# A change to a kernel

A Trainium2 kernel in Tile. Each change is traced through the code before it is run; then its result is given, and at the end why.

## The inputs

From the reference program:

~~~python
D_MODEL = 1024
BATCH = 1
SEQ = 1024
DEPTH = 2
CTX_LEN = 256
GRID_W = 64
N_EVEN = (DEPTH + 1) // 2
N_ODD = DEPTH // 2
NORM_EPS = 1e-6
F32 = jnp.float32
LRU_WIDTH = D_MODEL
LRU_HEADS = 8
LRU_HEAD_DIM = LRU_WIDTH // LRU_HEADS
LRU_CONV = 4
LRU_C = 8.0
S5_WIDTH = D_MODEL // 2
S5_GROUP = 16
S5_GROUPS = S5_WIDTH // S5_GROUP
S5_STATE = 64
S5_DT_MIN = 1e-3
S5_DT_MAX = 1e-1
EVEN_SPLITS = (LRU_WIDTH, 2 * LRU_WIDTH, 2 * LRU_WIDTH + S5_WIDTH)
EVEN_IN = 2 * LRU_WIDTH + 2 * S5_WIDTH
EVEN_MIX = LRU_WIDTH + S5_WIDTH
MLA_HEADS = 8
MLA_Q_RANK = 384
MLA_KV_RANK = 256
MLA_NOPE = 128
MLA_ROPE = 64
MLA_V = 128
MLA_WIDTH = MLA_HEADS * MLA_V
MLA_SPLITS = (MLA_Q_RANK, MLA_Q_RANK + MLA_KV_RANK, MLA_Q_RANK + MLA_KV_RANK + MLA_ROPE)
MLA_IN = MLA_Q_RANK + MLA_KV_RANK + MLA_ROPE + MLA_WIDTH
MLA_SCALE = 1.0 / math.sqrt(MLA_NOPE + MLA_ROPE)
ROPE_AXIS = MLA_ROPE // 2
ROPE_BASE = 10000.0
Q_BLOCK = 128
kernel_name = 'hybrid_rglru_s5_mla_prefix_dit'
~~~

The reference program's inputs, by name, type and shape:

~~~text
x: float32 [1, 1024, 1024]
c: float32 [1, 1024]
ctx: float32 [1, 256, 1024]
c_ctx: float32 [1024]
norm_g: float32 [2, 1024]
mod_w: float32 [2, 1024, 3072]
mod_b: float32 [2, 3072]
ev_w_in: float32 [1, 1024, 3072]
lru_conv_w: float32 [1, 4, 1024]
lru_conv_b: float32 [1, 1024]
lru_wr: float32 [1, 2, 8, 128, 128]
lru_br: float32 [1, 2, 1024]
lru_wi: float32 [1, 2, 8, 128, 128]
lru_bi: float32 [1, 2, 1024]
lru_lam: float32 [1, 2, 1024]
s5_lam_re: float32 [1, 2, 32, 64]
s5_lam_im: float32 [1, 2, 32, 64]
s5_log_dt: float32 [1, 2, 32, 64]
s5_b_re: float32 [1, 2, 32, 64, 16]
s5_b_im: float32 [1, 2, 32, 64, 16]
s5_c_re: float32 [1, 2, 32, 16, 64]
s5_c_im: float32 [1, 2, 32, 16, 64]
s5_d: float32 [1, 32, 16]
s5_glu_w: float32 [1, 512, 512]
s5_glu_b: float32 [1, 512]
ev_w_out: float32 [1, 1536, 1024]
mla_w_in: float32 [1, 1024, 1728]
mla_q_norm: float32 [1, 384]
mla_w_uq: float32 [1, 384, 1536]
mla_kv_norm: float32 [1, 256]
mla_w_ukv: float32 [1, 256, 2048]
mla_w_out: float32 [1, 1024, 1024]
final_g: float32 [1024]
~~~

## The kernel

This version passes the check below. Parts that the changes do not touch are left out, as marked.

~~~python
import math
from contextlib import ExitStack
import numpy as np
import concourse.bass as bass
import concourse.tile as tile
from concourse import mybir
F32 = mybir.dt.float32
F32R = mybir.dt.float32r
AF = mybir.ActivationFunctionType
ALU = mybir.AluOpType
PSUM = bass.MemoryType.PSUM
DRAM = bass.MemoryType.DRAM
NCTX, NLAT, NT = 256, 1024, 1280
BLK = ((0, 256), (256, 512), (768, 512))
SEG = ((0, 256, 1), (256, 1024, 0))
CH, NCH = 8, 160
EXT = NCH + 32
MAGIC = 1.5 * 2.0 ** 23
TWO_PI = float(np.float32(6.283185))
ONE_PI = TWO_PI / 2
# ... lines 21 to 26 left out
def shape_constants():
# ... lines 28 to 35 left out
    kpow = np.stack([ang, mag], 1).astype(np.float32)
    c = np.arange(NCH)[None, :]
    tau = np.where(d == 0, c, np.where(c < 32, 31 - c, 191 - c)).astype(np.float32)
    dmask = np.zeros((4, 2, 16, 16), np.float32)
# ... lines 40 to 42 left out
    row = (t // 64).astype(np.float32)[:, None] * inv
# ... lines 44 to 50 left out
    return {
        "ident": ident, "sel": np.tile(np.eye(32, 2, dtype=np.float32), (4, 1)), "kpow": kpow, "tau": tau,
# ... lines 53 to 117 left out
class Kernel:
    def __init__(self, ctx, tc, t):
        self.tc, self.nc, self.t = tc, tc.nc, t
        self.const = ctx.enter_context(tc.tile_pool(name="const", bufs=1))
        self.dram = ctx.enter_context(tc.tile_pool(name="dram", bufs=1, space=DRAM))
# ... lines 123 to 126 left out
    def pool(self, name, side="left"):
        return self.tc.alloc_tile_pool(name=name, bufs=1, side=side, reuse_waits="tile")
    def tl(self, pool, shape, tag, bufs, dtype=F32):
        self.n += 1
        return pool.tile(shape, dtype, name=f"{tag}_{self.n}", tag=tag, bufs=bufs)
    def big(self, shape=(128, NT), dtype=F32, name="b"):
        self.n += 1
        return self.slots.tile(list(shape), dtype, name=f"{name}_{self.n}", tag="big", bufs=11)
    def far(self, shape=(128, NT), dtype=F32, name="f"):
        self.n += 1
        return self.rslots.tile(list(shape), dtype, name=f"{name}_{self.n}", tag="far", bufs=16)
# ... lines 138 to 141 left out
        return self.extra.tile(list(shape), dtype, name=f"{name}_{self.n}", tag="more", bufs=7)
    def bslot(self, shape=(128, NT), dtype=F32, name="s"):
        self.n += 1
        return self.bp.tile(list(shape), dtype, name=f"{name}_{self.n}", tag="b", bufs=8)
    def bank(self, shape, tag, bufs):
        n = math.prod(shape[1:])
        p = self.tl(self.ps, [128, 512], tag, bufs)[:, 0:n]
        if len(shape) == 2:
            return p
        names = "abc"[:len(shape) - 1]
        return p.rearrange(f"p ({' '.join(names)}) -> p {' '.join(names)}", **dict(zip(names, shape[1:])))
    def split(self, raw, pool, tag, bufs, shape):
        nc = self.nc
        self.n += 1
        hi = pool.tile(shape, F32R, name=f"{tag}_hi_{self.n}", tag=tag + "h", bufs=bufs)
        nc.scalar.copy(hi, raw)
        lo = pool.tile(shape, F32R, name=f"{tag}_lo_{self.n}", tag=tag + "l", bufs=bufs)
        nc.vector.tensor_sub(lo, raw, hi.bitcast(F32))
        return hi, lo
    def weights(self, src, k, n=128):
        return self.weight_parts(self.raw_weights(src, k, n))
    def raw_weights(self, src, k, n=128):
        self.n += 1
        raw = self.wp.tile([128, k, n], F32, name=f"wraw_{self.n}", tag="wraw", bufs=1)
        self.nc.sync.dma_start(raw, src)
        return raw
    def weight_parts(self, raw):
        return self.split(raw, self.wp, "w", 2, list(raw.shape))
# ... lines 170 to 173 left out
    def mm3(self, out, w, x, start, stop):
        mm = self.nc.tensor.matmul
        mm(out, w[0], x[0], start=start, stop=False)
        mm(out, w[0], x[1], start=False, stop=False)
        mm(out, w[1], x[0], start=False, stop=stop)
# ... lines 179 to 184 left out
    def load_const(self, *names):
        nc, t = self.nc, self.t
        for name in names:
            a = self.const.tile(list(t[name].shape), F32, name=f"c_{name}", tag=f"c_{name}")
            nc.sync.dma_start(a, t[name])
            setattr(self, name, a)
    def set_const(self):
        nc, c = self.nc, self.const
        self.ones = c.tile([128, 128], F32, name="ones")
        nc.vector.memset(self.ones, 1.0)
        self.ones_r = c.tile([128, 128], F32R, name="ones_r")
        nc.vector.tensor_copy(self.ones_r, self.ones)
        self.eps = c.tile([128, 1], F32, name="eps")
        nc.vector.memset(self.eps, EPS)
        self.anew = c.tile([128, EXT], F32, name="anew")
        nc.vector.memset(self.anew, 1.0)
        nc.vector.memset(self.anew[0:64, 0:1], 0.0)
        nc.vector.memset(self.anew[64:128, EXT - 1:EXT], 0.0)
        self.half_pi = c.tile([128, 1], F32, name="half_pi")
        nc.vector.memset(self.half_pi, math.pi / 2)
        self.cs = c.tile([128, 8, 32], F32, name="cs")
        nc.vector.memset(self.cs, 0.0)
        nc.scalar.activation(self.cs[:, :, 0:2], self.cT, AF.Silu)
        self.gneg = c.tile([128, 29], F32, name="gneg")
        nc.vector.tensor_scalar(self.gneg, self.gains[:, 0:29], -1.0, None, ALU.mult)
        self.mod = {}
        for layer, part in ((0, 0), (0, 1), (0, 2), (1, 0), (1, 1), (1, 2)):
            self.mod[layer, part] = c.tile([128, 2, 8], F32, name=f"mod{layer}{part}")
    def mod_load(self, runs, alloc):
        nc, t = self.nc, self.t
        tiles = []
        for j in range(4):
            m = alloc([128, 2, 512], name="mw")
            c0 = 0
            for layer, part, k0, nk in runs:
                a = part * 1024 + 128 * k0
                nc.sync.dma_start(m[:, :, c0:c0 + 128 * nk],
                                  t["mod_w"][layer, 256 * j:256 * j + 256, a:a + 128 * nk].rearrange("(a p) c -> p a c", a=2))
                c0 += 128 * nk
            tiles.append(m)
        return tiles
    def mod_unit(self, *a):
        for _ in self.mod_steps(*a):
            pass
    def mod_steps(self, runs, tiles, alloc, tag="s5", bufs=2):
        nc = self.nc
        pm = self.bank([128, 512], tag, bufs)
        for kt in range(8):
            g = 32 * (kt % 4)
            nc.tensor.matmul(pm[g:g + 32, :], self.cs[:, kt, :], tiles[kt // 2][:, kt % 2], start=(kt < 4), stop=(kt >= 4))
        row = alloc([128, 512], name="mrow")
        nc.vector.tensor_copy(row, pm)
        yield
        pt = self.bank([128, 4, 2], tag, bufs)
        for cc in range(4):
            nc.tensor.matmul(pt[:, cc], row[:, 128 * cc:128 * cc + 128], self.sel, start=True, stop=True)
        c0 = 0
        for layer, part, k0, nk in runs:
            for i in range(2):
                nc.vector.tensor_add(self.mod[layer, part][:, i, k0:k0 + nk], pt[:, c0:c0 + nk, i],
                                     self.mod_b[:, layer, part, k0:k0 + nk])
            c0 += nk
    def norm_scale(self, layer, k0, nk):
        sc = self.mod[layer, 1]
        g = self.gneg[:, 8 * layer + k0:8 * layer + k0 + nk]
        for i in range(2):
            self.nc.vector.scalar_tensor_tensor(sc[:, i, k0:k0 + nk], sc[:, i, k0:k0 + nk], 1.0, g, ALU.add, ALU.mult)
    def neg_rstd(self, banks, r, n):
        nc = self.nc
        for ps, s, z in banks:
            nc.scalar.activation(r[:, s:s + z], ps, AF.Ln, bias=self.eps, scale=1.0 / n)
        for ps, s, z in banks:
            e = r[:, s:s + z]
            t = self.row((128, z))
            nc.scalar.activation(e, e, AF.Exp, scale=-0.5)
            nc.scalar.activation(t, e, AF.Square, scale=math.sqrt(0.5 / n))
            nc.vector.scalar_tensor_tensor(t, ps, n * EPS, t, ALU.add, ALU.mult)
            nc.vector.scalar_tensor_tensor(e, t, -1.5, e, ALU.add, ALU.mult)
        return r
    def column_sums(self, acc, n=NT, tag="g", bufs=3):
        blocks = BLK if n == NT else [(s, min(512, n - s)) for s in range(0, n, 512)]
        banks = []
        for s, z in blocks:
            p = self.bank([128, z], tag, bufs)
            self.nc.tensor.matmul(p, self.ones, acc[:, s:s + z], start=True, stop=True)
            banks.append((p, s, z))
        return banks
    def token_rstd(self, accs, n, chans, tag="g", bufs=3):
        nc = self.nc
        nb = n // 128
        ps = self.bank([128, nb], tag, bufs)
        for j in range(nb):
            for i, acc in enumerate(accs):
                nc.tensor.matmul(ps[:, j:j + 1], acc[:, 128 * j:128 * j + 128], self.ones[:, 0:1],
                                 start=i == 0, stop=i == len(accs) - 1)
        return self.rstd_of(ps, chans), n
    def rstd_of(self, ps, chans):
        nc = self.nc
        nb = ps.shape[1]
        m = self.tl(self.const, [128, 3, 10], "rstd", 2)
        e, t, h = (m[:, i, 0:nb] for i in range(3))
        nc.scalar.activation(e, ps, AF.Sqrt, bias=self.eps, scale=1.0 / chans)
        nc.vector.tensor_scalar(h, ps, 0.5 / chans, 0.5 * EPS, ALU.mult, ALU.add)
        nc.vector.reciprocal(e, e)
        nc.vector.tensor_mul(t, e, e)
        nc.vector.tensor_mul(t, t, h)
        nc.vector.scalar_tensor_tensor(e, t, -1.5, e, ALU.add, ALU.mult)
        return e
    def spread(self, rstd, tag="g", bufs=3):
        e, n = rstd
        banks = []
        for s, z in BLK if n == NT else [(s, min(512, n - s)) for s in range(0, n, 512)]:
            p = self.bank([128, z], tag, bufs)
            for a in range(0, z, 128):
                j = (s + a) // 128
                self.nc.tensor.matmul(p[:, a:a + 128], e[:, j:j + 1].to_broadcast([128, 128]), self.ident, start=True, stop=True)
            banks.append((p, s, z))
        return banks
# ... lines 303 to 319 stand in the diff
        ts(n_, th, INV_2PI, MAGIC, ALU.mult, ALU.add)
        ts(n_, n_, -MAGIC, None, ALU.add)
        stt(u, n_, -C1, th, ALU.mult, ALU.add)
        stt(u, n_, -C2, u, ALU.mult, ALU.add)
        stt(u, n_, -C3, u, ALU.mult, ALU.add)
        ts(u, u, INV_2PI, None, ALU.mult)
# ... lines 326 to 352 stand in the diff
        nc.vector.reciprocal(den, den)
# ... lines 354 to 364 stand in the diff
        nc.vector.memset(bb[:, :, 32], 0.0)
        vx = lambda *shape: self.tl(sp, [128, *shape], "vx", 4)
        b_r, b_i = vx(32, 16), vx(32, 16)
        for k, b in enumerate((b_r, b_i)):
            nc.sync.dma_start(b, t["s5bc"][:, k])
        f_r, f_i = bc(fr, 16), bc(fi, 16)
        for k, (p, q, op) in enumerate(((b_r, b_i, ALU.subtract), (b_i, b_r, ALU.add))):
            y1, y2 = vx(32, 16), vx(32, 16)
            tt(y1, f_r, p, ALU.mult)
            tt(y2, f_i, q, ALU.mult)
            tt(bb[:, k, 0:32], y1, y2, op)
        return Pre, Pim, bb, ccp
    def s5_phases(self):
        nc = self.nc
        self.phdr = self.dram.tile([16, 128, 3, 2, NCH], F32, name="phdr")
        for q in range(4):
            v, n, m = (self.big([128, 8, NCH], name=a) for a in ("phase", "cosine", "negsin"))
            turn = self.s5_u8[:, 8 * q:8 * q + 8].unsqueeze(2).to_broadcast([128, 8, NCH])
            nc.vector.tensor_tensor(v, turn, self.tau.unsqueeze(1).to_broadcast([128, 8, NCH]), ALU.mult)
            nc.vector.tensor_scalar(n, v, MAGIC, -MAGIC, ALU.add, ALU.add)
            nc.vector.tensor_sub(v, v, n)
            yield
            nc.scalar.activation(n, v, AF.Abs)
            nc.scalar.activation(m, v, AF.Sin, scale=-TWO_PI)
            nc.scalar.activation(v, v, AF.Sin, scale=TWO_PI)
            nc.scalar.activation(n, n, AF.Sin, scale=-TWO_PI, bias=self.half_pi)
            for i, a in enumerate((n, v, m)):
                nc.gpsimd.dma_start(self.phdr[4 * q:4 * q + 4, :, i].rearrange("b p g c -> p b (g c)"),
                                  a.rearrange("p (b g) c -> p b (g c)", b=4))
            yield
    def s5_weights(self, Pre, Pim, bb, ccp):
        nc, sp = self.nc, self.sp
        tt, stt = nc.vector.tensor_tensor, nc.vector.scalar_tensor_tensor
        scr = self.s5scr = self.dram.tile([16, 128, 4, 2, 128], F32, name="s5scr")
        seq = self.s5seq = self.dram.tile([32, 16, 256], F32, name="s5seq")
        vx = lambda *shape: self.tl(sp, [128, *shape], "vx", 4)
        b4 = lambda a, m: a.unsqueeze(2).to_broadcast([128, 4, m, 16])
        p4 = lambda a: a.unsqueeze(3).to_broadcast([128, 4, a.shape[2], 16])
        for Q in range(8):
            gs = slice(4 * Q, 4 * Q + 4)
            if Q % 4 == 0:
                Kt = self.tl(sp, [128, 4, 144], "s5K", 1)
                pads = []
                for k in range(2):
                    p = self.tl(sp, [128, 16, 32], "pad", 2)
                    nc.gpsimd.memset(p, 0.0)
                    hg = slice(4 * Q, 4 * Q + 16)
                    nc.vector.tensor_copy(p[0:64, :, 0:16], bb[0:64, k, hg])
                    nc.vector.tensor_copy(p[64:128, :, 16:32], bb[64:128, k, hg])
                    pads.append(p)
            Vs = []
            for k in range(2):
                V, x = vx(4, 8, 16), vx(4, 8, 16)
                pr, pi = p4(Pre[:, gs, 0:8]), p4(Pim[:, gs, 0:8])
                tt(x, pi, b4(bb[:, 1 - k, gs], 8), ALU.mult)
                tt(V, pr, b4(bb[:, k, gs], 8), ALU.mult)
                Vs.append((V, x))
                yield
            for k, (V, x) in enumerate(Vs):
                tt(V, V, x, ALU.subtract if k == 0 else ALU.add)
                pt = self.bank([128, 4, 128], "s5", 2)
                for g in range(4):
                    nc.tensor.transpose(pt[:, g], V[:, g].rearrange("p j h -> p (j h)"), self.ident)
                st = self.tl(sp, [128, 4, 128], "st", 2)
                nc.scalar.copy(st, pt)
                self.stores.append((scr[2 * Q:2 * Q + 2, :, k].rearrange("b p g n -> p b g n"),
                                    st.rearrange("p (b g) n -> p b g n", b=2)))
                yield
            Cs = []
            for k in range(2):
                C, x = vx(4, 9, 16), vx(4, 9, 16)
                pr, pi = p4(Pre[:, gs, 8:17]), p4(Pim[:, gs, 8:17])
                tt(x, pi, b4(ccp[:, 1 - k, gs], 9), ALU.mult)
                tt(C, pr, b4(ccp[:, k, gs], 9), ALU.mult)
                Cs.append((C, x))
                yield
            for k, (C, x) in enumerate(Cs):
                if k == 0:
                    tt(C, C, x, ALU.subtract)
                else:
                    stt(C, C, -1.0, x, ALU.mult, ALU.subtract)
                for b in range(2):
                    self.stores.append((scr[2 * Q + b, :, 2 + k],
                                        C[:, 2 * b:2 * b + 2, 1:9].rearrange("p g m h -> p g (m h)")))
                yield
            Cs = [C for C, _ in Cs]
            pk = self.bank([128, 144], "s5", 2)
# ... lines 452 to 454 left out
                for k in range(2):
                    C = Cs[k][:, g4].rearrange("p m h -> p (m h)")
                    nc.tensor.matmul(o[:, 16:144], pads[k][:, g % 16], C[:, 16:144], start=(k == 0), stop=(k == 1))
                for k in range(2):
                    both = bb[:, k, g:g + 2].rearrange("p g h -> p (g h)")
                    nc.tensor.matmul(o[:, 0:16], both, Cs[k][:, g4, 0], start=(k == 0), stop=(k == 1))
            nc.scalar.copy(Kt[:, Q % 4], pk)
            stt(Kt[:, Q % 4, 0:16], self.dmask, self.s5d[:, Q:Q + 1], Kt[:, Q % 4, 0:16], ALU.mult, ALU.add)
            if Q % 4 == 3:
                dst = seq[4 * Q - 12:4 * Q + 4].rearrange("(q g) h n -> g h q n", g=4)
                for g4 in range(4):
                    a = 32 * g4
                    self.stores.append((dst[g4, :, :, 128:256], Kt[a:a + 16, :, 0:128]))
                    self.stores.append((dst[g4, :, :, 0:128], Kt[a + 16:a + 32, :, 16:144]))
            yield
    def start(self, outs):
        nc, t = self.nc, self.t
        mp = self.pool("mod0")
        mw = lambda shape, name: self.tl(mp, shape, name, 6)
        unit = lambda part, u: ((0, part, 4 * u, 4),)
        xt, xp, self.n0 = [], [], []
        def load_x(n):
            for kt in range(len(xt), len(xt) + n):
                x = self.big([128, NT], name="xT")
                nc.sync.dma_start(x, t["xT"][kt])
                xt.append(x)
        def raw(nt, alloc=None):
            if not alloc:
                return self.raw_weights(t["w_in"][nt], 8)
# ... lines 484 to 509 stand in the diff
            if kt:
                nc.vector.tensor_add(acc, acc, sq)
        def normed(kt):
            x = xt[kt]
            for s, z, i in SEG:
                e = slice(s, s + z)
                nc.vector.scalar_tensor_tensor(x[:, e], x[:, e], sc[:, i, kt:kt + 1], rs[:, e], ALU.mult, ALU.mult)
        def n_parts(kt):
            x = xt[kt]
            hi, lo = self.far(dtype=F32R, name="n0hi"), self.far(dtype=F32R, name="n0lo")
            for s, z, i in SEG:
                e = slice(s, s + z)
                b = sh[:, i, kt:kt + 1]
                nc.scalar.activation(hi[:, e], x[:, e], AF.Identity, bias=b)
# ... lines 524 to 533 stand in the diff
            for kt in range(8):
# ... lines 535 to 576 stand in the diff
            next(steps, None)
            self.norm_scale(0, 4, 4)
            m.append(self.mod_load(unit(0, 1), mw))
            next(run)
# ... lines 581 to 694 stand in the diff
    def w_in(self, nts, evacs=()):
        ws = [self.weights(self.t["w_in"][nt], 8) for nt in nts]
        ps = [[self.bank([128, z], tag, 3) for _, z in BLK] for tag, _ in zip(("mm", "g"), nts)]
        def part(w, p, b, kt):
            s, z = BLK[b]
            self.mm3(p[b], (w[0][:, kt], w[1][:, kt]), tuple(a[:, s:s + z] for a in self.n0[kt]), kt == 0, kt == 7)
        if len(nts) == 1:
            for b in range(3):
                for kt in range(8):
                    part(ws[0], ps[0], b, kt)
        else:
            for kt in range(8):
                for w, p in zip(ws, ps):
                    for b in range(3):
                        part(w, p, b, kt)
        for evac, p in zip(evacs, ps):
            for b, (s, z) in enumerate(BLK):
                evac(p[b], s, z)
        return ps
    def fill(self, n=1):
        for _ in range(n):
            if self.fillers:
                self.raw_in(*self.fillers.pop(0))
    def raw_in(self, nt, out):
        nc = self.nc
        self.w_in((nt,), (self.raw_evac(out),))
    def raw_evac(self, out):
        def evac(p, s, z):
            o = self.row((128, z))
            self.nc.scalar.copy(o, p)
            self.nc.sync.dma_start(out[:, s:s + z], o)
        return evac
    def lru_prep(self):
        nc = self.nc
        lam = self.lru[:, :, 5:7]
        sp = self.big([128, 4, 8, 2], name="lrusp")
        e, s, s2, q = (sp[:, i] for i in range(4))
        tt, ts, stt = nc.vector.tensor_tensor, nc.vector.tensor_scalar, nc.vector.scalar_tensor_tensor
        nc.scalar.activation(e, lam, AF.Abs)
        nc.scalar.activation(e, e, AF.Exp, scale=-1.0)
        ts(s, e, 2.0, None, ALU.add)
        nc.vector.reciprocal(s, s)
        tt(s, s, e, ALU.mult)
        tt(s2, s, s, ALU.mult)
        ts(q, s2, 1.0 / 17, 1.0 / 15, ALU.mult, ALU.add)
        for k in (13, 11, 9, 7, 5, 3, 1):
            tt(q, q, s2, ALU.mult)
            ts(q, q, 1.0 / k, None, ALU.add)
        tt(q, q, s, ALU.mult)
        ts(e, lam, -1.0, 0.0, ALU.mult, ALU.max)
        stt(q, q, 2.0, e, ALU.mult, ALU.add)
        self.lru_s = self.const.tile([128, 2, 8, 2], F32, name="lrus")
        ts(self.lru_s[:, 0], q, -8.0, None, ALU.mult)
        ts(self.lru_s[:, 1], q, 4.0, None, ALU.mult)
# ... lines 749 to 751 left out
    def conv_in(self, h, p, b):
        s, z = BLK[b]
        if b == 0:
            self.xa[h], self.us[h] = self.big(name="xa"), [self.big(name="u")]
        self.nc.scalar.copy(self.xa[h][:, s:s + z], p)
        self.nc.scalar.activation(self.us[h][0][:, s:s + z], p, AF.Identity, bias=self.lru[:, h, 4:5], scale=self.lru[:, h, 2:3])
    def conv_tap(self, h, i):
        k, d = ((0, -2), (1, -1), (3, 1))[i]
        x, u = self.xa[h], self.us[h][0]
        for s, z, _ in SEG:
            a, b = s + max(0, -d), s + z - max(0, d)
            self.nc.vector.scalar_tensor_tensor(u[:, a:b], x[:, a + d:b + d], self.lru[:, h, k:k + 1], u[:, a:b], ALU.mult, ALU.add)
    def conv_parts(self, h):
        del self.xa[h]
        self.us[h] += self.split_big(self.us[h][0])
    def convolve(self, h, banks):
        for b, p in enumerate(banks):
            self.conv_in(h, p, b)
        for i in range(3):
            self.conv_tap(h, i)
        self.conv_parts(h)
    def s5t(self, shape, tag, bufs=1):
        return self.tl(self.sp, shape, tag, bufs)
    def recurrences(self, steps):
        nc = self.nc
        stt, scan, tt, ts = (nc.vector.scalar_tensor_tensor, nc.vector.tensor_tensor_scan, nc.vector.tensor_tensor,
                             nc.vector.tensor_scalar)
        rv = lambda v, s, z: v[:, s:s + z][:, ::-1]
        class Head:
            def __init__(x, h):
                x.h, x.r, x.i, x.a, x.raw, x.gw = h, {}, {}, {}, {}, {}
            def U(x, d):
                x.raw[d] = self.tl(self.gp, [128, 2, 128], "gwraw", 2)
                nc.sync.dma_start(x.raw[d], self.t["gate_w"][x.h, :, 2 * d:2 * d + 2])
            def V(x, d):
                x.gw[d] = self.split(x.raw.pop(d), self.gp, "gw", 2, [128, 2, 128])
            def G(x, d, q):
                o = (x.i if q else x.r)[d] = self.big(name="ri"[q])
                hi, lo = self.us[x.h][1:]
# ... lines 791 to 825 left out
            def O(x):
                lo = self.big([128, NT], F32R, name="lo")
# ... lines 828 to 894 left out
        tiles = [("gate", *gates.pop(0))]
# ... lines 896 to 900 left out
        class Tiles:
            n, b, n_raw = 0, 0, 1
            raws, ws, ps = [], [self.first], {}
            def load(x):
                if x.n_raw < len(tiles):
                    kind, i, _ = tiles[x.n_raw]
                    src, k = {"glu": (t["glu_w"], 4), "out": (t["w_out"], 6)}.get(kind, (t["w_in"], 8))
                    src = src[i // 2, :, 6 * (i % 2):6 * (i % 2) + 6] if kind == "out" else src[i]
# ... lines 909 to 914 left out
            def P(x):
# ... lines 916 to 922 left out
                src = {"glu": lambda: x.y, "out": lambda: self.mix[6 * (i % 2):6 * (i % 2) + 6]}.get(kind, lambda: self.n0)()
# ... lines 924 to 950 left out
            def X(x, i):
# ... lines 952 to 988 left out
        def run(w, n):
# ... lines 990 to 1018 left out
    def split_big(self, m, width=NT, alloc=None):
        nc, alloc = self.nc, alloc or self.big
        hi = alloc([128, width], F32R, name="hi")
        nc.scalar.copy(hi, m)
        lo = alloc([128, width], F32R, name="lo")
        nc.vector.tensor_sub(lo, m, hi.bitcast(F32))
        return hi, lo
    def layer0(self):
# ... lines 1027 to 1032 left out
        self.slots = self.pool("L")
        self.wp = self.pool("wp", "right")
        self.rslots = self.pool("n0", "right")
        urows = lambda d, i: d[128 * i:128 * i + 128]
        steps = self.start([urows(self.udr, i) for i in range(4)])
# ... lines 1038 to 1062 left out
    def out0(self, stream):
# ... lines 1064 to 1069 left out
        self.xrs, self.x1 = {}, {}
        load_xr(0)
        for dt in range(8):
            if dt < 6:
                mw = self.mod_load(runs[dt], self.big)
            if dt == 7:
                self.x1 = {i: self.load_x1(i) for i in range(3)}
            for i in range(6):
# ... lines 1078 to 1082 left out
                if i == 3 and dt < 6:
                    unit = self.mod_steps(runs[dt], mw, self.row)
# ... lines 1085 to 1091 left out
    def norm1(self):
# ... lines 1093 to 1095 left out
        for dt in range(8):
            al = self.far if dt < 6 else self.big
            hi = al([128, NT + 2], F32R, name="n1hi")
            lo = al([128, NT + 2], F32R, name="n1lo")
# ... lines 1100 to 1102 left out
            for s, z, i in ((0, 256, 1), (258, NLAT, 0)):
                e = slice(s, s + z)
                xs = x[:, 0:256] if i else x[:, 256:]
                sc = self.mod[1, 1][:, i, dt:dt + 1]
# ... lines 1107 to 1109 left out
    def proj1(self, nt, lat, spread=False, alloc=None):
# ... lines 1111 to 1114 left out
        bias = self.wp.tile([128, 2], F32, name=f"bias{nt}", tag="bias", bufs=4)
        off = NCTX if lat else 0
        if lat:
            blocks = [(256 + 342 * i, 342) for i in range(3)]
        else:
            blocks = [(0, 258), (258, 512), (770, 512)]
        ps = [self.bank([128, z], "mm", 3) for _, z in blocks]
# ... lines 1122 to 1125 left out
        for b, kt in order:
# ... lines 1127 to 1137 left out
    def low_rank(self, nts, lat, alloc=None):
# ... lines 1139 to 1142 left out
        for m, nt in enumerate(nts):
            o, bias = self.proj1(nt, lat, alloc=alloc)
# ... lines 1145 to 1147 left out
            if m == 0:
                acc = self.big([128, n], name="acc")
# ... lines 1150 to 1155 left out
    def normed(self, os, sums, n, g0, alloc):
        nc = self.nc
        r = self.neg_rstd(sums, self.big([128, n], name="rq"), 128 * len(os))
        res = []
        for m, o in enumerate(os):
            nc.vector.scalar_tensor_tensor(o, o, self.gneg[:, g0 + m:g0 + m + 1], r, ALU.mult, ALU.mult)
            res.append(self.split_big(o, n, alloc))
        return res
# ... lines 1164 to 1176 left out
    def layer1(self):
# ... lines 1178 to 1181 left out
        kr, bias = self.proj1(0, False, True)
# ... lines 1183 to 1200 left out
    def gate1(self, h):
        g, bias = self.proj1(6 + h, True)
        self.nc.scalar.activation(g, g, AF.Silu, bias=bias[:, 1:2])
# ... lines 1204 to 1240 left out
    def load_q(self, h):
        nc = self.nc
        halves = [slice(c, c + NLAT // 2) for c in (0, NLAT // 2)]
        raw = self.qraw()
# ... lines 1245 to 1249 left out
        yield [lambda e=e: part(e) for e in halves]
# ... lines 1251 to 1259 left out
        yield [lambda e=e: part_r(e) for e in halves]
# ... lines 1261 to 1264 left out
        return sg, self.big([128, NLAT], name="oh")
# ... lines 1266 to 1287 left out
    def attention(self):
# ... lines 1289 to 1293 left out
        mm = nc.tensor.matmul
        def products(u, e, d, s, z):
            h, p_ = u
            k, q, qr, _, _ = st[h]
            c0 = 256 * p_ + 128 * e
            qs, ks = slice(c0, c0 + 128), slice(s, s + z)
            mm(d, q[0][:, qs], k[0][:, ks], start=True, stop=False)
            mm(d, q[0][:, qs], k[1][:, ks], start=False, stop=False)
            mm(d, q[1][:, qs], k[0][:, ks], start=False, stop=False)
            mm(d, qr[:, qs], self.kr[0][:, ks], start=False, stop=False)
            mm(d, qr[:, qs], self.kr[1][:, ks], start=False, stop=True)
        class Unit:
# ... lines 1306 to 1322 left out
            def E(x, e):
                sm = x.sm[e]
# ... lines 1325 to 1330 left out
            def N(x, e):
                sm = x.sm[e]
# ... lines 1333 to 1360 left out
            def Z(x):
                h, p = x.u
                _, _, _, sg, o = st[h]
# ... lines 1364 to 1370 left out
        with self.tc.manual_schedule():
# ... lines 1372 to 1375 left out
            raw = {}
            def split(n):
                w[n] = self.weight_parts(raw.pop(n))
            made = {}
            for n in range(len(units) + 2):
# ... lines 1381 to 1383 left out
                if h < 7:
                    if p == 0:
# ... lines 1386 to 1388 left out
                        pair = h // 2 + 1
# ... lines 1390 to 1424 left out
        self.os, self.x2, self.acc2, self.wo, self.last_sq = {}, {}, {}, {}, ()
# ... lines 1426 to 1444 left out
    def load_wo(self, j):
        b, dt = divmod(j, 8)
        if j % 2:
            raw = self.qraw().rearrange("p (k n) -> p k n", n=128)
            self.nc.sync.dma_start(raw, self.t["w_o"][dt])
        else:
            raw = self.raw_weights(self.t["w_o"][dt], 8)
# ... lines 1452 to 1454 left out
    def wo_steps(self, j):
        nc = self.nc
        def part(i):
            if i == 0:
                if j % 4 < 2:
                    parts = (self.tl(self.wp, [128, 8, 128], n, 2, F32R) for n in ("wh", "wl"))
# ... lines 1461 to 1477 left out
        def products(k0):
            if not p:
                p.append(self.bank([128, z], "S", 4))
            w = self.wo[j]
            for kt in range(k0, k0 + 2):
                self.mm3(p[0], (w[0][:, kt], w[1][:, kt]), tuple(self.os[b, kt][:, i, e] for i in range(2)), kt == 0, kt == 7)
            if k0 == 6:
                x = self.x2[j][:, e]
                nc.vector.scalar_tensor_tensor(x, p[0], self.mod[1, 2][:, 0, dt:dt + 1], x, ALU.mult, ALU.add)
                if dt == 0:
                    self.acc2[b] = self.tl(self.at1, [128, 512], "v", 20)
                    nc.scalar.activation(self.acc2[b][:, e], x, AF.Square)
                else:
                    sq = self.tl(self.at2, [128, z], "ph", 3)
                    nc.scalar.activation(sq, x, AF.Square)
                    if j == 15 and e.start:
                        self.last_sq = (sq,)
                    else:
                        nc.vector.tensor_add(self.acc2[b][:, e], self.acc2[b][:, e], sq)
# ... lines 1497 to 1499 left out
        (r, _, _), = self.spread(rstd, "pv", 1)
# ... lines 1501 to 1510 left out
        half, parts = slice(0, 512), (slice(0, 256), slice(256, 512))
# ... lines 1512 to 1551 left out
def program(tc, t, upto=None):
    with ExitStack() as ctx:
        k = Kernel(ctx, tc, t)
        for phase in ((k.layer0, k.layer1), (k.attention, k.release)):
            with tc.tile_pool(name="ps", bufs=1, space=PSUM, reuse_waits="tile") as k.ps:
# ... lines 1557 to 1569 left out
~~~

## The check

Each version is built for the chip and then run in the instruction-level simulator with its race detector on. The run must end, and the outputs must be finite and agree with the reference within bounds. A version can fail by a data race, a semaphore race, a deadlock, NaN or inf, wrong values, a read of memory that it has not written, or a refusal by the build. The simulator fills memory that was never written with NaN and refuses most reads of bytes that still belong to an earlier tile. Tile gives a tile its slot at its first write; tiles of one tag take their slots in the order in which the code first writes them, while other ready work may be reordered; a deadlock over slots is found when the kernel is built.

## Change 1, to the kernel above

~~~diff
--- before.py
+++ after.py
@@ -303,17 +303,17 @@
     def s5_turns(self):
         nc, c = self.nc, self.const
         tt, ts, stt = nc.vector.tensor_tensor, nc.vector.tensor_scalar, nc.vector.scalar_tensor_tensor
-        LI, LD = self.s5p[:, 1], self.s5p[:, 2]
-        sm = self.big([128, 5, 32], name="s5a")
-        dt, lr, th, n_, u = (sm[:, i] for i in range(5))
-        self.s5_rho = c.tile([128, 32], F32, name="s5rho")
-        self.s5_u8 = c.tile([128, 32], F32, name="s5u8")
+        LR, LI, LD = self.s5p[:, 0], self.s5p[:, 1], self.s5p[:, 2]
         NP = 19
+        sm = self.big([128, 9, 32], name="s5a")
+        dt, lr, th, n_, u, den, nr, x1, x2 = (sm[:, i] for i in range(9))
+        self.s5_rho, self.s5_u8, self.s5_f = (c.tile([128, *z], F32, name=n)
+                                              for n, z in (("s5rho", (32,)), ("s5u8", (32,)), ("s5f", (2, 32))))
         v, w, sn, hs = (self.big([128, 32, NP], name=n) for n in ("s5v", "s5w", "s5sin", "s5half"))
         bc = lambda a: a.unsqueeze(2).to_broadcast([128, 32, NP])
         kk = lambda i: self.kpow[:, i].unsqueeze(1).to_broadcast([128, 32, NP])
         nc.scalar.activation(dt, LD, AF.Exp)
-        tt(lr, self.s5p[:, 0], dt, ALU.mult)
+        tt(lr, LR, dt, ALU.mult)
         tt(w, bc(lr), kk(1), ALU.mult)
         nc.scalar.activation(w, w, AF.Exp)
         tt(th, LI, dt, ALU.mult)
@@ -326,27 +326,21 @@
         tt(v, bc(u), kk(0), ALU.mult)
         ts(sn, v, MAGIC, -MAGIC, ALU.add, ALU.add)
         tt(v, v, sn, ALU.subtract)
+        nc.scalar.activation(hs, v, AF.Sin, scale=ONE_PI)
+        nc.scalar.activation(sn, v, AF.Sin, scale=TWO_PI)
+        yield
         nc.vector.tensor_copy(self.s5_u8, v[:, :, 18])
         nc.vector.tensor_copy(self.s5_rho, w[:, :, 18])
-        nc.scalar.activation(hs, v, AF.Sin, scale=ONE_PI)
-        nc.scalar.activation(sn, v, AF.Sin, scale=TWO_PI)
         tt(hs, hs, hs, ALU.mult)
         ts(hs, hs, -2.0, 1.0, ALU.mult, ALU.add)
         tt(hs, hs, w, ALU.mult)
         tt(sn, sn, w, ALU.mult)
-        return hs, sn
-    def s5_small(self, hs, sn):
-        nc, t, sp = self.nc, self.t, self.sp
-        tt, ts = nc.vector.tensor_tensor, nc.vector.tensor_scalar
-        LR, LI = self.s5p[:, 0], self.s5p[:, 1]
-        sm = sp.tile([128, 7, 32], F32, name="s5small")
-        den, nr, fr, fi, x1, x2, _ = (sm[:, i] for i in range(7))
-        bc = lambda a, k: a.unsqueeze(2).to_broadcast([128, 32, k])
-        Pre, Pim = (sp.tile([128, 32, 19], F32, name=n) for n in ("s5pre", "s5pim"))
-        nc.vector.tensor_copy(Pre, hs)
-        nc.vector.tensor_copy(Pim, sn)
-        ts(nr, Pre[:, :, 17], -1.0, None, ALU.add)
-        ai = Pim[:, :, 17]
+        self.s5pow = self.dram.tile([2, 128, 32 * NP], F32, name="s5pow")
+        for i, p in enumerate((hs, sn)):
+            nc.gpsimd.dma_start(self.s5pow[i], p.rearrange("p g k -> p (g k)"))
+        yield
+        ts(nr, hs[:, :, 17], -1.0, None, ALU.add)
+        ai = sn[:, :, 17]
         tt(den, LR, LR, ALU.mult)
         tt(x1, LI, LI, ALU.mult)
         tt(den, den, x1, ALU.add)
@@ -354,11 +348,19 @@
         tt(x1, nr, LR, ALU.mult)
         tt(x2, ai, LI, ALU.mult)
         tt(x1, x1, x2, ALU.add)
-        tt(fr, x1, den, ALU.mult)
+        tt(self.s5_f[:, 0], x1, den, ALU.mult)
         tt(x1, ai, LR, ALU.mult)
         tt(x2, nr, LI, ALU.mult)
         tt(x1, x1, x2, ALU.subtract)
-        tt(fi, x1, den, ALU.mult)
+        tt(self.s5_f[:, 1], x1, den, ALU.mult)
+    def s5_small(self):
+        nc, t, sp = self.nc, self.t, self.sp
+        tt = nc.vector.tensor_tensor
+        bc = lambda a, k: a.unsqueeze(2).to_broadcast([128, 32, k])
+        Pre, Pim = (sp.tile([128, 32, 19], F32, name=n) for n in ("s5pre", "s5pim"))
+        for i, p in enumerate((Pre, Pim)):
+            nc.sync.dma_start(p.rearrange("p g k -> p (g k)"), self.s5pow[i])
+        fr, fi = self.s5_f[:, 0], self.s5_f[:, 1]
         ccp = sp.tile([128, 2, 32, 16], F32, name="s5c")
         nc.sync.dma_start(ccp, t["s5bc"][:, 2:4])
         bb = sp.tile([128, 2, 33, 16], F32, name="s5bb")
@@ -484,26 +486,28 @@
             r = alloc([128, 8, 128], name="wraw")
             nc.sync.dma_start(r, t["w_in"][nt])
             return r
-        def products(w, p, src, kt):
-            for b, (s, z) in enumerate(BLK):
+        GAP = ((0, 256), (258, 512), (770, 512))
+        WIDE = ((0, 258), *GAP[1:])
+        def products(w, p, src, kt, blocks):
+            for b, (s, z) in enumerate(blocks):
                 self.mm3(p[b], (w[0][:, kt], w[1][:, kt]), tuple(a[:, s:s + z] for a in src[kt]), kt == 0, kt == 7)
-        def pair(ws, src):
+        def pair(ws, src, blocks=BLK):
             ps = [[], []]
             for i in range(10):
                 for n, tag in enumerate(("mm", "g")):
                     k = i - 2 * n
                     if k == 0:
-                        ps[n] += [self.bank([128, z], tag, 3) for _, z in BLK]
+                        ps[n] += [self.bank([128, z], tag, 3) for _, z in blocks]
                     if 0 <= k < 8:
-                        products(ws[n], ps[n], src, k)
+                        products(ws[n], ps[n], src, k, blocks)
                 yield ps
         def x_parts(kt):
             x = xt[kt]
-            hi, lo = self.far(dtype=F32R, name="xhi"), self.far(dtype=F32R, name="xlo")
+            hi, lo = (self.far([128, NT + 2], F32R, n) for n in ("xhi", "xlo"))
             for s, z, i in SEG:
-                e = slice(s, s + z)
-                nc.scalar.activation(hi[:, e], x[:, e], AF.Copy, scale=sc[:, i, kt:kt + 1])
-                nc.vector.scalar_tensor_tensor(lo[:, e], x[:, e], sc[:, i, kt:kt + 1], hi.bitcast(F32)[:, e], ALU.mult, ALU.subtract)
+                e, g = slice(s, s + z), slice(s + 2 - 2 * i, s + z + 2 - 2 * i)
+                nc.scalar.activation(hi[:, g], x[:, e], AF.Copy, scale=sc[:, i, kt:kt + 1])
+                nc.vector.scalar_tensor_tensor(lo[:, g], x[:, e], sc[:, i, kt:kt + 1], hi.bitcast(F32)[:, g], ALU.mult, ALU.subtract)
             xp.append((hi, lo))
             sq = self.big([128, NT], name="sq") if kt else acc
             nc.scalar.activation(sq, x, AF.Square)
@@ -524,10 +528,14 @@
                 nc.vector.scalar_tensor_tensor(lo[:, e], x[:, e], b, hi.bitcast(F32)[:, e], ALU.add, ALU.subtract)
             self.n0.append((hi, lo))
         by_chunk = lambda a: a.rearrange("p (c j) -> p j c", j=CH)
-        def chunks(p, copy):
+        def chunks(p, copy, rs=None):
             o = self.big([128, CH, NCH], name="chunks")
             for q, (s, z) in zip(p, BLK):
-                copy(o[:, ::-1, s // CH:(s + z) // CH], by_chunk(q))
+                d = o[:, ::-1, s // CH:(s + z) // CH]
+                if rs is None:
+                    copy(d, by_chunk(q[:, 0:z]))
+                else:
+                    nc.vector.tensor_mul(d, by_chunk(q[:, 0:z]), by_chunk(rs[:, s:s + z]))
             return o
         def shift_of(w):
             p = self.bank([128, 4], "s5", 2)
@@ -535,42 +543,48 @@
                 nc.tensor.matmul(p, w[0][:, kt], parts[:, kt], start=kt == 0, stop=False)
                 nc.tensor.matmul(p, w[1][:, kt], parts[:, kt], start=False, stop=kt == 7)
             return p
-        def put(o, dst, shift=None):
-            if shift is not None:
-                bias = self.tl(self.const, [128, 2], "bias0", 2)
-                nc.vector.tensor_reduce(bias, shift.rearrange("p (a i) -> p i a", a=2), mybir.AxisListType.X, ALU.add)
-                for s, z, i in SEG:
-                    c = slice(s // CH, (s + z) // CH)
-                    nc.scalar.activation(o[:, :, c], o[:, :, c], AF.Identity, bias=bias[:, i:i + 1])
+        def bias_of(p, shift):
+            bias = self.tl(self.const, [128, 2], "bias0", 2)
+            if shift:
+                nc.vector.tensor_reduce(bias, p.rearrange("p (a i) -> p i a", a=2), mybir.AxisListType.X, ALU.add)
+            else:
+                nc.vector.tensor_copy(bias, p)
+            return bias
+        def put(o, dst, bias):
+            for s, z, i in SEG:
+                c = slice(s // CH, (s + z) // CH)
+                nc.scalar.activation(o[:, :, c], o[:, :, c], AF.Identity, bias=bias[:, i:i + 1])
             nc.gpsimd.dma_start(dst, o)
         with self.tc.manual_schedule():
-            self.load_const("cT")
+            self.load_const("s5p", "kpow", "cT", "sel", "mod_b", "gains")
             m = [self.mod_load(unit(1, 0), mw)]
-            self.load_const("sel", "mod_b", "gains")
             raws = [raw(16)]
-            load_x(2)
+            load_x(1)
             raws.append(raw(17, self.big))
-            load_x(2)
+            load_x(3)
             m.append(self.mod_load(unit(1, 1), mw))
             load_x(4)
             self.load_const("ident")
-            self.load_const("s5p", "kpow", "tau", "lru", "dmask", "s5d")
+            self.load_const("tau", "lru", "dmask", "s5d")
             self.set_const()
+            turns = self.s5_turns()
+            next(turns)
             sh, sc = self.mod[0, 0], self.mod[0, 1]
             self.mod_unit(unit(1, 0), m[0], self.row)
             self.norm_scale(0, 0, 4)
             ws = [self.weight_parts(raws[0])]
             acc = self.big([128, NT], name="acc0")
-            run = pair(ws, xp)
+            run = pair(ws, xp, GAP)
             x_parts(0)
             ws.append(self.weight_parts(raws[1]))
-            r = raw(0)
+            r = raw(18)
             m.append(self.mod_load(unit(0, 0), mw))
             next(run)
             x_parts(1)
             next(run)
             x_parts(2)
             x_parts(3)
+            next(turns)
             steps = self.mod_steps(unit(1, 1), m[1], self.row)
             next(steps)
             next(run)
@@ -581,114 +595,98 @@
             x_parts(4)
             x_parts(5)
             next(run)
+            w2 = [self.split(r, mp, "wx", 2, [128, 8, 128])]
+            r = raw(19)
             x_parts(6)
             x_parts(7)
             steps = self.mod_steps(unit(0, 0), m[2], self.row)
             next(run)
             next(steps)
-            hi = self.big(dtype=F32R, name="acchi")
-            nc.scalar.copy(hi, acc)
-            lo = self.far(dtype=F32R, name="acclo")
-            nc.vector.tensor_sub(lo, acc, hi.bitcast(F32))
             next(run)
             next(steps, None)
-            rs = self.far(name="rs0")
+            rs = self.big(name="rs0")
             sums = []
-            def sum_of(b, tag, bufs):
+            def sum_of(b):
                 s, z = BLK[b]
-                p = self.bank([128, z], tag, bufs)
-                for i, e in enumerate((hi, lo)):
-                    nc.tensor.matmul(p, self.ones_r, e[:, s:s + z], start=i == 0, stop=i == 1)
+                p = self.bank([128, z], "s5", 2)
+                nc.tensor.matmul(p, self.ones, acc[:, s:s + z], start=True, stop=True)
                 sums.append((p, s, z))
-            sum_of(1, "s5", 2)
-            sum_of(2, "s5", 2)
             ps = next(run)
-            o = [chunks(ps[0], nc.vector.tensor_copy)]
+            sum_of(1)
+            sum_of(2)
+            o = [chunks(ps[0], nc.scalar.copy)]
             self.neg_rstd(sums, rs, 1024)
             next(run)
-            sum_of(0, "mm", 3)
+            sum_of(0)
             self.neg_rstd(sums[2:], rs, 1024)
             ps = next(run)
+            o.append(chunks(ps[1], None, rs))
+            w2.append(self.split(r, mp, "wx", 2, [128, 8, 128]))
+            r = raw(0)
+            m.append(self.mod_load(unit(2, 0), mw))
+            run = pair(w2, xp, WIDE)
             steps = self.mod_steps(unit(0, 1), m[3], self.row)
             next(steps)
-            normed(0)
             next(steps, None)
             parts = self.const.tile([128, 8, 2, 2], F32R, name="shparts")
             shT = sh.rearrange("p i k -> p k i")
             nc.vector.tensor_copy(parts[:, :, 0], shT)
             nc.vector.tensor_sub(parts[:, :, 1], shT, parts.bitcast(F32)[:, :, 0])
-            normed(1)
-            n_parts(0)
-            o.append(chunks(ps[1], nc.scalar.copy))
-            shifts = [shift_of(w) for w in ws]
-            w2 = [self.split(r, mp, "wx", 2, [128, 8, 128])]
-            r = raw(1)
+            for kt in range(8):
+                for k in range(2):
+                    nc.scalar.copy(xp[kt][k][:, 256:258], parts[:, kt, k])
+            nc.vector.tensor_mul(o[0][:, ::-1], o[0][:, ::-1], by_chunk(rs))
+            normed(0)
             w3 = []
-            run = pair(w2, self.n0)
-            for k in range(2):
-                nc.vector.tensor_mul(o[k][:, ::-1], o[k][:, ::-1], by_chunk(rs))
-            normed(2)
-            n_parts(1)
-            for i in range(8):
+            for i in range(10):
                 ps = next(run)
                 if i == 0:
-                    w2.append(self.split(r, mp, "wx", 2, [128, 8, 128]))
-                    r = raw(18)
-                    m.append(self.mod_load(unit(2, 0), mw))
-                if i == 2:
+                    for k in range(2):
+                        put(o[k], outs[k], bias_of(shift_of(ws[k]), True))
                     m.append(self.mod_load(unit(2, 1), mw))
-                if i < 5:
-                    normed(i + 3)
-                if i < 6:
-                    n_parts(i + 2)
-                if i in (5, 7):
+                if i < 7:
+                    normed(i + 1)
+                if i in (2, 5):
+                    w3.append(self.weight_parts(r))
+                    r = raw(1 if i == 2 else 20)
+                if i in (5, 8):
                     next(steps, None)
-                if i in (4, 6):
-                    steps = self.mod_steps(unit(2, i // 2 - 2), m[2 + i // 2], self.row)
+                if i in (4, 7):
+                    steps = self.mod_steps(unit(2, (i - 4) // 3), m[4 + (i - 4) // 3], self.row)
                     next(steps)
-                if 1 <= i < 3:
-                    put(o[i - 1], outs[i - 1], shifts[i - 1])
-                if i in (5, 7):
-                    w3.append(self.weight_parts(r))
-                    r = raw(19 if i == 5 else 20)
-                if i == 6:
-                    powers = self.s5_turns()
-            phases = self.s5_phases()
-            next(phases)
-            self.xa, self.us = {}, {}
-            for b, p in enumerate(ps[0]):
-                self.conv_in(0, p, b)
-            for _ in range(2):
-                next(phases)
+                if i >= 2:
+                    n_parts(i - 2)
+                if i in (7, 9):
+                    k = i // 2 - 1
+                    bias = bias_of(ps[k - 2][0][:, 256:258], False)
+                    o.append(chunks(ps[k - 2], None, rs))
+                    put(o[k], outs[k], bias)
+            run = pair(w3, self.n0)
+            next(turns, None)
+            self.lru_prep()
             mp.release()
             self.gp = self.pool("gw")
             self.sp = self.pool("setup")
-            next(run)
-            ps = next(run)
-            for b, p in enumerate(ps[1]):
-                self.conv_in(1, p, b)
-            for h in range(2):
-                for i in range(3):
-                    self.conv_tap(h, i)
-                self.conv_parts(h)
-                for _ in range(2):
-                    next(phases)
-            run = pair(w3, self.n0)
-            small = None
+            self.xa, self.us = {}, {}
+            phases = self.s5_phases()
             for i in range(10):
                 ps = next(run)
                 if i == 1:
-                    small = self.s5_small(*powers)
-                if i == 2:
-                    self.lru_prep()
+                    small = self.s5_small()
+                if i < 8:
+                    next(phases)
                 if i == 7:
                     self.first = [self.tl(self.wp, [128, 8, 128], t, 2, F32R) for t in ("wh", "wl")]
                     nc.scalar.copy(self.first[0], r)
                     nc.vector.tensor_sub(self.first[1], r, self.first[0].bitcast(F32))
                 if i in (7, 9):
-                    put(chunks(ps[i // 2 - 3], nc.scalar.copy), outs[i // 2 - 1])
-            for _ in phases:
-                pass
+                    h = i // 2 - 3
+                    for b, p in enumerate(ps[h]):
+                        self.conv_in(h, p, b)
+                    for k in range(3):
+                        self.conv_tap(h, k)
+            for h in range(2):
+                self.conv_parts(h)
         return self.s5_weights(*small)
     def row(self, shape=(128, 512), name="row"):
         return self.tl(self.rp, list(shape), "row", 2)
~~~

### Trace

1. The diff, hunk by hunk.
 - `s5_turns` becomes a generator. `sm` grows to [128, 9, 32], const tile `s5f` is new, and `v, w, sn, hs` stay in tag "big". The powers go to DRAM `s5pow`.
 - `s5_small` reloads Pre and Pim from `s5pow` and reads `s5_f`.
 - `products` and `pair` take `blocks`: GAP or WIDE, or BLK by `pair`'s default. `xhi`/`xlo` become [128, NT+2] in tag "far".
 - `chunks` may multiply by `rs`. `put` takes a bias, made by `bias_of`.
 - Schedule: constants load first, and `turns = self.s5_turns(); next(turns)` comes right after `set_const`. `acchi`/`acclo` go, `rs0` moves to "big", and all sums use tag "s5".
 - Weights 18 and 19 multiply `xp`. Weights 1 and 20 move to `w3` with 0. `lru_prep`, the phases and the convolution of both heads move to the last loop.

2. Columns of `xp`. For i=1, s=0 and z=256, so g = 0..256. For i=0, s=256 and z=1024, so g = 258..1282. GAP reads 0..256, 258..770 and 770..1282, so the first run never touches 256:258. WIDE reads 0..258. Those two columns are written by `nc.scalar.copy(xp[kt][k][:, 256:258], parts[:, kt, k])` for all eight kt before the first `next(run)` of the WIDE run. Every byte is written before it is read.

3. Meaning of those columns. `parts[:, kt, 0]` is the rounded shift for i=0 and i=1, and index 1 is the remainder. Column 256 of block 0 therefore becomes W·sh for i=0, and column 257 that for i=1. `bias_of(..., False)` copies both, and `put` picks `bias[:, i:i + 1]` per SEG. The values agree with the old path, since the normalised input is x·sc·rs + sh, and `chunks(..., rs)` multiplies only columns 0:z with BLK z=256. The operands are one PSUM and one SBUF input on the Vector engine, and the Trainium skill's PSUM page limits such an instruction to one PSUM tensor input. Legal.

4. Slots of "far", 16. `xp` fills all 16. `n_parts(i - 2)` at i=2 needs two slots. The WIDE run reads `xp[0]` last for n=1 at k=0, which is i=2, and `next(run)` comes first. At i=5, `n_parts(3)` follows k=3. At i=9, `n_parts(7)` follows k=7. Each pair of slots frees in time, and `rs0` no longer wants one.

5. PSUM: "mm" 3, "g" 3 and "s5" 2 make eight banks. `sum_of(1)` and `sum_of(2)` hold both "s5" banks. `sum_of(0)` comes after `self.neg_rstd(sums, rs, 1024)`, so it can take the first one. No overrun here.

6. Index of `m`: (1,0), (1,1), (0,0), (0,1), (2,0), (2,1). `m[4 + (i - 4) // 3]` gives 4 at i=4 and 5 at i=7. Both exist.

7. Slots of "big", 11, by `tag="big", bufs=11`. Does the early `next(turns)` fit? First writes in code order:
 - `load_x(1)`: x0, 1 slot.
 - `raw(17, self.big)`: 2.
 - `load_x(3)`: x1 to x3, 5.
 - `load_x(4)`: x4 to x7, 9.
 - `load_const` and `set_const` use const only, 9.
 - In `s5_turns`: `nc.scalar.activation(dt, LD, AF.Exp)` first writes `sm`, 10.
 - `tt(w, bc(lr), kk(1), ALU.mult)` first writes `w`, 11.
 - `tt(v, bc(u), kk(0), ALU.mult)` first writes `v`, 12.
 - `sn` follows at `ts(sn, v, MAGIC, ...)`, 13, and `hs` at the Sin, 14.
 The smaller shapes do not help, because every tile of the tag takes a whole slot.

8. Can one of the first eleven be released before `v`? Their last uses:
 - x0..x7: `x_parts(kt)` reads them, then `normed(kt)` writes and `n_parts(kt)` reads them, in the WIDE loop. All are later.
 - raw 17: read by `ws.append(self.weight_parts(raws[1]))`, after `x_parts(0)`.
 - `sm`: `u` feeds `v` itself, and `den`, `nr`, `x1`, `x2` are used after the second yield.
 - `w`: read by `tt(sn, sn, w, ALU.mult)`, after the first yield and after `v`.
 None is done before `v` is written.

9. Could raw 17 alone break the stall if other ready work overtakes? Its split is a Scalar copy and a Vector subtract, and the block is under `self.tc.manual_schedule()`, so the Vector instruction stands behind the `v` write. Suppose it did run early: one slot serves `v`, and `sn` then needs a twelfth. The eight x tiles plus `sm, w, v, sn, hs` are 13 live tiles against 11, whatever raw 17 does. The x tiles cannot be released ahead. `normed` needs `rs`, a "big" tile first written after `sn`, and tiles of one tag are first written in code order. `x_parts` from kt=1 also needs `sq`, another later "big" tile. The circle is closed on any order.

10. Could the x tiles instead take slots after the turns? Their DMAs precede `next(turns)` in code, and first writes in a tag keep that order. No. The old code called `self.s5_turns()` at i=6 of its n0 loop, after `n_parts(7)` had run at i=5, when all x tiles had been consumed. That room is absent here.

11. Remaining places. `s5_small` is called at i=1 of the last loop, after `next(turns, None)`, so `s5pow` and `s5_f` are written first by name. `s5_turns` reads `s5p` and `kpow`, which the first `load_const` loads. `set_const` needs `cT` and `gains`, loaded as well. `tau` is loaded before `s5_phases`. The pool total cannot be formed from the printed lines.

12. Weighing. The column gap, biases, PSUM banks and "far" slots all close. The "big" tag does not: `v` in `s5_turns` asks for a twelfth slot while eleven are held by tiles whose last uses lie behind it, and 13 tiles must be live before the first yield. This holds on every schedule and is met when the build assigns slots, before any value is computed. The forecast is a deadlock over slots.

Verdict before the run: it deadlocks (chance of passing: 4 in 100).

### Result

The version deadlocked.

~~~text
DeadlockException: Deadlock detected!
Tile s5v_20_171 (needed by I-186, InstTensorTensor from kernel.py::326) is waiting for a slot of tag 'big' of pool 'L' (bufs=11); all of that tag's slots are held by s5a_19_167, s5w_21_172, wraw_7_110, xT_10_116, xT_15_126, xT_16_128, xT_17_130, xT_18_132, xT_6_108, xT_8_112, xT_9_114.
Tile wraw_32_227 (needed by I-228, InstDMACopy from kernel.py::166) is waiting for a slot of tag 'wraw' of pool 'wp' (bufs=1); all of that tag's slots are held by wraw_5_106.
If the tiles on a line above must be live at the same time, raise bufs= for their tag or give some of them another tag.
  line 1564, in kernel: with tile.TileContext(nc) as tc:
~~~

## Trying a fix

Steps 7 to 9 found this: `s5v_20_171` waits at I-186 while `s5a_19_167`, `s5w_21_172`, `wraw_7_110` and eight `xT` tiles hold the eleven "big" slots. `wraw_32_227` waits only because the split of `wraw_5_106` stands behind that stall. The five temporaries need slots elsewhere and an earlier end.

~~~diff
--- before.py
+++ after.py
@@ -306,9 +306,9 @@
         LR, LI, LD = self.s5p[:, 0], self.s5p[:, 1], self.s5p[:, 2]
         NP = 19
-        sm = self.big([128, 9, 32], name="s5a")
+        sm = self.far([128, 9, 32], name="s5a")
         dt, lr, th, n_, u, den, nr, x1, x2 = (sm[:, i] for i in range(9))
         self.s5_rho, self.s5_u8, self.s5_f = (c.tile([128, *z], F32, name=n)
                                               for n, z in (("s5rho", (32,)), ("s5u8", (32,)), ("s5f", (2, 32))))
-        v, w, sn, hs = (self.big([128, 32, NP], name=n) for n in ("s5v", "s5w", "s5sin", "s5half"))
+        v, w, sn, hs = (self.far([128, 32, NP], name=n) for n in ("s5v", "s5w", "s5sin", "s5half"))
         bc = lambda a: a.unsqueeze(2).to_broadcast([128, 32, NP])
         kk = lambda i: self.kpow[:, i].unsqueeze(1).to_broadcast([128, 32, NP])
@@ -586,4 +586,5 @@
             x_parts(3)
             next(turns)
+            next(turns, None)
             steps = self.mod_steps(unit(1, 1), m[1], self.row)
             next(steps)
@@ -663,5 +664,4 @@
                     put(o[k], outs[k], bias)
             run = pair(w3, self.n0)
-            next(turns, None)
             self.lru_prep()
             mp.release()
~~~

The "far" tag then holds five temporaries plus eight parts of x0 to x3, 13 of 16, and all five end before x_parts(5) needs a seventeenth slot. In "big", eight x tiles, raw 17 and `acc` make ten; later x, `rs` and two chunk tiles make exactly eleven once `acc` ends. No slot grows, since 608 floats fit in 1282. The risks are that tight count and pool totals resting on left-out lines. Chance of passing: 82 in 100.

The patched version passed the check.

The patched version passed in the simulator; it was not run on a chip. The pass confirms that the far and big counts close and that the pool totals fit. It does not test the moved tiles or the moved last section separately. The patch cures the fault and adds no wait beyond slot reuse. It gives up one thing: the last section of `s5_turns` no longer stands after the WIDE run but directly behind the second.

## Why change 1 failed

Every tile of a tag takes a whole slot, whatever its shape, and keeps it until its last use. The rule that one tag's tiles are first written in code order is given with the check, and the size of the tag is in `bufs=11` of `big`. A tile whose last use waits for a later first write of its tag, by its data or by an engine's fixed order, cannot make room for it.

In the passing kernel `s5_turns` ran at `i == 6`, after `n_parts(7)` had used the last x tile.

On a chip. The build stops while the instructions are being ordered, so no program exists and nothing reaches a chip.

The trace in hindsight. The forecast was right, and by the reported cause. Step 7 decided it with its count of first writes, and the conclusions of steps 8 to 10, which hold, show that no holder can leave first. One detail of step 8 is wrong: `normed(0)` stands before the WIDE loop, not in it, but still after the turns. Three parts of step 1 are false, none touching the forecast. Weight 20 does not go to `w3`: `w3` holds 0 and 1, and 20 becomes `self.first` in the last loop, as before. And `self.lru_prep()` now stands before the last loop, where the old code called it inside the loop at `i == 2`. The convolution moves into that loop only in part: `conv_in` and `conv_tap` are called in it, but `self.conv_parts(h)` for both heads stands after it. The trace did not mention the second wait, for `wraw` in pool `wp`. Step 11 left the pool total open, as printed lines do not form it; the patched version, with the same [128, NT + 2] `xhi` and `xlo`, shows that it fits. The column gap, biases and banks closed in steps 2 to 5 also stand in the patched version, which showed no second fault.

To carry over. When a block that allocates from a shared tag is moved earlier, count the tag's live tiles at each of its first writes, listing each holder's last use, and compare with `bufs`. Do the same for any tag that the block's tiles are moved to.
